# A change to a kernel

A Trainium2 kernel in Tile for eight cores. Each change is traced through the code before it is run; then its result is given, and at the end why.

## The inputs

From the reference program:

~~~python
D_MODEL = 1024
BATCH = 1
SEQ = 256
DEPTH = 2
CTX_LEN = 256
GRID_W = 64
N_MIXERS = 2
FFN_DIM = 2816
N_FOURIER_GROUPS = 4
FOURIER_GROUP_DIM = D_MODEL // N_FOURIER_GROUPS
RET_HEADS = 4
RET_QK_DIM = D_MODEL // RET_HEADS
RET_V_DIM = 2 * D_MODEL // RET_HEADS
RET_QK_TOTAL = RET_HEADS * RET_QK_DIM
RET_V_TOTAL = RET_HEADS * RET_V_DIM
RET_IN_DIM = 2 * RET_QK_TOTAL + 2 * RET_V_TOTAL
RET_CHUNK = 128
ROPE_BASE = 10000.0
N_MOD = 9
NORM_EPS = 1e-6
N_FOURIER_LAYERS = (DEPTH + N_MIXERS - 1) // N_MIXERS
N_RET_LAYERS = DEPTH // N_MIXERS
kernel_name = "hybrid_fourier_retention_prefix_dit"
_drawn_inputs = setup_float32
def setup_float32(seed: int = 0) -> dict:
    key = jax.random.key(0)
    ks = jax.random.split(key, 16)
    f32 = jnp.float32
    base_rate = -np.log(1.0 - 2.0 ** (-5.0 - np.arange(RET_HEADS, dtype=np.float32)))
    base_rate = jnp.asarray(base_rate, dtype=f32)
    return {
        "x": jax.random.normal(ks[0], (BATCH, SEQ, D_MODEL), f32),
        "c": jax.random.normal(ks[1], (BATCH, D_MODEL), f32),
        "ctx": jax.random.normal(ks[2], (BATCH, CTX_LEN, D_MODEL), f32),
        "c_ctx": jax.random.normal(ks[3], (D_MODEL,), f32),
        "ada_w": jax.random.normal(ks[4], (DEPTH, D_MODEL, N_MOD * D_MODEL), f32) * (0.5 * D_MODEL ** -0.5),
        "ada_b": jax.random.normal(ks[5], (DEPTH, N_MOD * D_MODEL), f32) * 0.01,
        "norm_g": 1.0 + 0.02 * jax.random.normal(ks[6], (DEPTH, 3, D_MODEL), f32),
        "final_g": 1.0 + 0.02 * jax.random.normal(ks[7], (D_MODEL,), f32),
        "ffn_w_gate": jax.random.normal(ks[8], (DEPTH, 2, D_MODEL, FFN_DIM), f32) * D_MODEL ** -0.5,
        "ffn_w_up": jax.random.normal(ks[9], (DEPTH, 2, D_MODEL, FFN_DIM), f32) * D_MODEL ** -0.5,
        "ffn_w_down": jax.random.normal(ks[10], (DEPTH, 2, FFN_DIM, D_MODEL), f32) * FFN_DIM ** -0.5,
        "four_w": jax.random.normal(ks[11], (N_FOURIER_LAYERS, D_MODEL, D_MODEL), f32) * D_MODEL ** -0.5,
        "four_b": jax.random.normal(ks[12], (N_FOURIER_LAYERS, D_MODEL), f32) * 0.01,
        "ret_w_in": jax.random.normal(ks[13], (N_RET_LAYERS, D_MODEL, RET_IN_DIM), f32) * D_MODEL ** -0.5,
        "ret_w_out": jax.random.normal(ks[14], (N_RET_LAYERS, RET_V_TOTAL, D_MODEL), f32) * RET_V_TOTAL ** -0.5,
        "ret_decay": base_rate * (1.0 + 0.05 * jax.random.normal(ks[15], (N_RET_LAYERS, 2, RET_HEADS), f32)),
    }
def setup_float32(seed=0):
    import zlib
    import numpy as np
    out = dict(_drawn_inputs(seed))
    spreads = {}
    factors = {'ada_b': 3.777, 'norm_g': 5.184, 'final_g': 7.761, 'four_b': 40.283}
    for name, (base, spread) in spreads.items():
        noise = np.random.default_rng([zlib.crc32(name.encode()), seed]).standard_normal(out[name].shape)
        drawn = base * np.exp(spread * noise) if base else spread * noise
        out[name] = __import__('jax').numpy.asarray(drawn.astype(out[name].dtype))
    for name, factor in factors.items():
        out[name] = (out[name] * factor).astype(out[name].dtype)
    return out
def setup_inputs():
    return {k: jnp.asarray(v).astype(jnp.bfloat16) for k, v in setup_float32(0).items()}
~~~

## The kernel

This version passes the check below. Parts that the changes do not touch are left out, as marked.

~~~python
import math
import numpy as np
import ml_dtypes
import concourse.bass as bass
from concourse import mybir
BF = mybir.dt.bfloat16
F32 = mybir.dt.float32
U16 = mybir.dt.uint16
I32 = mybir.dt.int32
ALU = mybir.AluOpType
ACT = mybir.ActivationFunctionType
AX = mybir.AxisListType
ALLC = ("core_a", "core_b", "hbm")
GROUPS = [list(range(8))]
EPS = 1e-6
RS_WINDOW = 5.0
AG_WINDOW = 1.6
def input_shard_spec():
    return {
        "c": (None, ALLC),
        "c_ctx": (ALLC,),
        "ada_w": (None, ALLC, None),
# ... lines 23 to 46 left out
    def __init__(self, s, t0, n, tag, name):
        self.s, self.t0, self.n, self.tag, self.name = s, t0, n, tag, name
        self.nh = n // 128
        self.pay = n + 2 + 2 * self.nh
def kernel(tc, ins, outs):
    with tc.manual_schedule(
        engines={
            mybir.EngineType.PE,
            mybir.EngineType.DVE,
            mybir.EngineType.Activation,
            mybir.EngineType.SP,
        }
    ):
        emit(tc, ins, outs)
def emit(tc, ins, outs):
# ... lines 62 to 65 left out
    L = Str(0, 0, 256, "0", "lat")
    C = Str(1, 0, 256, "1", "ctx")
    H = [Str(0, 0, 128, "h0", "lat"), Str(0, 128, 128, "h1", "ctx")]
    with (
        tc.sbuf_pool(name="w", bufs=1) as wp,
        tc.sbuf_pool(name="act", bufs=2) as ap_,
        tc.psum_pool(name="pgu", bufs=2) as pgu,
        tc.psum_pool(name="pdn", bufs=2) as pdn,
        tc.psum_pool(name="pm", bufs=2) as pm,
    ):
        NCST = 128 + 2 * 512 + 512
        cst = wp.tile([128, NCST], BF, name="cst")
        rows0 = wp.tile([24, 128], BF, name="rows0")
        rows = wp.tile([32, 128], BF, name="rows")
        cpt = wp.tile([128, 2], BF, name="cpt")
        xn = [wp.tile([128, 2, 1024], BF, name=f"xn{s}", tag=f"xw{s}") for s in range(2)]
        xin = [wp.tile([128, 2, 128], BF, name=f"xin{s}") for s in range(2)]
        wg = [[wp.tile([128, 8, 352], BF, name=f"wg{l}{j}", tag="wg", bufs=2) for j in range(2)] for l in range(2)]
        wu = [[wp.tile([128, 8, 352], BF, name=f"wu{l}{j}", tag="wu", bufs=2) for j in range(2)] for l in range(2)]
        wd = [[wp.tile([128, 3, 1024], BF, name=f"wd{l}{j}", tag="wd", bufs=2) for j in range(2)] for l in range(2)]
        wf = wp.tile([128, 8, 128], BF, name="wf")
        scr = wp.tile([128, 2, 512], F32, tag="xw0", name="scr0")
        scr2 = wp.tile([128, 2, 512], F32, tag="xw1", name="scr2")
        wvo = wp.tile([128, 8, 256], BF, tag="xw0", name="wvo")
        wo = wp.tile([128, 2, 1024], BF, tag="xw1", name="wo")
        dec = wp.tile([128, 2], BF, name="dec")
        ADA = {"0": (0, 0, 2), "A": (0, 2, 5), "B": (0, 5, 9), "C": (1, 0, 9)}
        adk0 = wp.tile([128, 2 * 1024], BF, name="adk0")
        adkA = wp.tile([128, 3 * 1024], BF, tag="wr", name="adkA")
        adkB = wp.tile([128, 4 * 1024], BF, tag="adk", name="adkB")
        adkC = wp.tile([128, 9 * 1024], BF, tag="adk", name="adkC")
        wr = wp.tile([128, 8, 4, 256], BF, tag="wr", name="wr")
# ... lines 98 to 105 left out
        def load(out_ap, in_ap, dep=None):
            i = nc.sync.dma_start(out=out_ap, in_=in_ap)
            if dep is not None:
                tc.add_manual_dep(i.ins, dep.ins.name, sync_dep, reason="load window")
            return i
        Q = []
        def put(us, out_ap, in_ap):
            Q.append((us, out_ap, in_ap))
        def pump(dep, budget):
            while Q and Q[0][0] <= budget:
                us, o_, i_ = Q.pop(0)
                load(o_, i_, dep)
                dep = None
                budget -= us
        def put_ada(g):
            l, m0, m1 = ADA[g]
            for m in range(m0, m1):
                put(0.78, adk[g][:, (m - m0) * 1024 : (m - m0 + 1) * 1024], ins["ada_w"][l][:, m * 1024 : m * 1024 + 1024])
        def put_gu(l, j, which):
            w, name = ((wg, "ffn_w_gate"), (wu, "ffn_w_up"))[which]
            src = ins[name][l, j].rearrange("(k p) f -> p k f", p=128)
            for h in range(2):
                put(1.07, w[l][j][:, 4 * h : 4 * h + 4, :], src[:, 4 * h : 4 * h + 4, :])
        def put_down(l, j):
            src = ins["ffn_w_down"][l, j]
            for k in range(2):
                put(0.78, wd[l][j][:, k, :], src[128 * k : 128 * k + 128, :])
            put(0.59, wd[l][j][0:96, 2, :], src[256:352, :])
        def put_x(s):
            src = ins[("x", "ctx")[s]][0].rearrange("(t p) d -> p t d", p=128)
            for h in range(2):
                put(0.78, xn[s][:, h, :], src[:, h, :])
        rows_zero = wp.tile([128, 1], BF, name="rows_zero")
# ... lines 139 to 144 left out
        dummy = wp.tile([128, 1], BF, name="dummy")
# ... lines 146 to 155 left out
        ones = wp.tile([128, 1], BF, name="ones")
        nc.vector.memset(ones[:], 1.0)
        zero = wp.tile([128, 1], BF, name="zero")
        nc.vector.memset(zero[:], 0.0)
        dif = wp.tile([128, 2, 256], BF, name="dif")
        nc.gpsimd.iota(
            dif[:], [[-128, 2], [1, 256]], base=0, channel_multiplier=-1, allow_small_or_imprecise_dtypes=True
        )
        difT = dif[:].rearrange("p t i -> p (t i)")
        blank = wp.tile([128, 256], BF, name="blank")
        nc.gpsimd.memset(blank[:], 0.0)
        def warm(n):
            ps = pm.tile([128, 256], F32, tag="m", name="ps_warm")
            for _ in range(n):
                nc.tensor.matmul(ps[:], blank[:, 0:128], blank[:], skip_group_check=True)
        st = {}
        rowT = wp.tile([128, 32], F32, name="rowT")
        xT = [wp.tile([128, 256], F32, name=f"xT{s}") for s in range(2)]
        mod = wp.tile([128, 2, 9, 2], F32, name="mod")
        gsc = wp.tile([128, 2, 3, 2], F32, name="gsc")
        shb = wp.tile([128, 2, 3, 2], BF, name="shb")
        def finish_mod(l, m):
            j, kind = divmod(m, 3)
            if kind == 0:
                nc.vector.tensor_copy(shb[:, l, j, :], mod[:, l, m, :])
            elif kind == 1:
                g = rowT[:, 18 + 3 * l + j : 19 + 3 * l + j]
                nc.vector.tensor_scalar(gsc[:, l, j, :], mod[:, l, m, :], 1.0, g, ALU.add, ALU.mult)
            elif j != 1:
                nc.vector.tensor_scalar(mod[:, l, m, :], mod[:, l, m, :], 0.5, None, ALU.mult)
        def ada_matmuls(g, mid=None):
            l, m0, m1 = ADA[g]
            n = m1 - m0
            ps = pm.tile([128, 8, n, 2], F32, tag="m", name="ps_adk")
            for m in range(n):
                for r in range(8):
                    c0 = m * 1024 + r * 128
                    nc.tensor.matmul(ps[:, r, m, :], adk[g][:, c0 : c0 + 128], cps[:])
            if mid is not None:
                mid()
            raw = ap_.tile([128, 8, n * 4], U16, tag="adas", name="adas", bufs=1)
            i = nc.vector.tensor_copy(raw[:].bitcast(F32), ps[:].rearrange("p r m s -> p r (m s)"))
            return raw, i
        def exchange(raw, rec, stream, **pattern):
            with tc.collective(replica_groups=GROUPS, shared_outs=[rec], sems=1, stream=stream) as cc:
                (recv,) = cc.sems
                inc = cc.remote_dma_broadcast_einops(rec, raw, remote_sem=recv, **pattern)
                cc.wait_inc(recv, inc, acquire=[rec])
        GATHER = dict(repeat="R p f -> S p R f")
        A2A = dict(rearrange="R p S f -> S p R f")
        def ada_partial(g, mid=None):
            raw, i = ada_matmuls(g, mid)
            rec = ap_.tile(list(raw.shape), U16, tag="adar", name="adar", bufs=1)
            exchange(raw[:], rec[:], "ada", **A2A)
            return rec
        def ada_finish(g, rec):
            l, m0, m1 = ADA[g]
            n = m1 - m0
            tot = ap_.tile([128, n, 2], F32, tag="adat", name="adat", bufs=1)
            nc.vector.tensor_reduce(
                tot[:].rearrange("p m s -> p (m s)"),
                rec[:].bitcast(F32).rearrange("p r c -> p c r"),
                AX.X,
                ALU.add,
            )
            bias = rowT[:, 9 * l + m0 : 9 * l + m1].unsqueeze(2).to_broadcast([128, n, 2])
            nc.vector.tensor_tensor(mod[:, l, m0:m1, :], tot[:], bias, ALU.add)
            for m in range(m0, m1):
                finish_mod(l, m)
        def ev_tile(S):
            return ap_.tile([128, 8, S.pay], U16, bufs=2 if S.n == 256 else 1, tag=f"every{S.tag}", name="every")
        def broadcast(S, raw):
            e = ev_tile(S)
            exchange(raw[:], e[:], S.name, **GATHER)
            return e[:].bitcast(BF)
        def all_to_all(S, send, dep, w=RS_WINDOW):
            rec = ap_.tile([128, 8, S.n], BF, bufs=1, tag=f"rec{S.tag[-1]}", name="rec")
            exchange(send[:], rec[:], S.name, **A2A)
            pump(dep, w)
            return rec
        class Gather:
            def __init__(self, S, l, j, both=False, split=False):
                self.S, self.split = S, split
                s, x = S.s, xT[S.s][:, S.t0 : S.t0 + S.n]
                self.raw = ap_.tile([128, S.pay], U16, tag=f"pay{S.tag}", name="pay")
                pay = self.raw[:].bitcast(BF)
                self.sq = ap_.tile([128, S.n], BF, tag=f"sq{S.tag}", name="sq")
                nc.vector.tensor_copy(pay[:, S.n : S.n + 2], shb[:, l, j, 0:2] if both else shb[:, l, j, s : s + 1].to_broadcast([128, 2]))
                nc.scalar.activation(out=self.sq[:], in_=x, func=ACT.Square)
                self.dep = nc.vector.tensor_scalar(pay[:, 0 : S.n], x, gsc[:, l, j, s : s + 1], None, ALU.mult)
                if split:
                    self.ev = ap_.tile(
                        [128, 8, S.n + 2], U16, bufs=2 if S.n == 256 else 1, tag=f"every{S.tag}", name="every"
                    )
                    exchange(self.raw[:, 0 : S.n + 2], self.ev[:], S.name, **GATHER)
            def send(self, w):
                S = self.S
                ps = pm.tile([128, S.nh], F32, tag="m", name="ps_ssq")
                for h in range(S.nh):
                    nc.tensor.matmul(ps[:, h : h + 1], self.sq[:, 128 * h : 128 * h + 128], ones[:])
                if self.split:
                    ssq = ap_.tile([128, 2 * S.nh], U16, tag=f"ssq{S.tag}", name="ssq")
                    dep = nc.vector.tensor_scalar(ssq[:].bitcast(F32), ps[:], 128.0 * EPS, None, ALU.add)
                    rec = ap_.tile([128, 8, 2 * S.nh], U16, tag=f"ssr{S.tag}", name="ssr")
                    exchange(ssq[:], rec[:], "ssq" + S.name, **GATHER)
                    st["ssq", S.tag] = rec
                    pump(dep, w)
                    return self.ev[:].bitcast(BF)
                dep = nc.vector.tensor_scalar(
                    self.raw[:, S.n + 2 :].bitcast(F32), ps[:], 128.0 * EPS, None, ALU.add
                )
                e = broadcast(S, self.raw)
                pump(dep, w)
                return e
        def rsqrt_steps(outs_, x, n, tag):
            w = ap_.tile([128, 3, n], F32, tag=f"rs{tag}", name="rs")
            y, t, p = w[:, 0, :], w[:, 1, :], w[:, 2, :]
            def a():
                nc.vector.tensor_scalar(y.bitcast(I32), x.bitcast(I32), -0.5, 1597463007.0, ALU.mult, ALU.add)
            def b():
                if n <= 2:
                    for h in range(n):
                        c = slice(h, h + 1)
                        nc.vector.scalar_tensor_tensor(t[:, c], y[:, c], x[:, c], y[:, c], ALU.mult, ALU.mult)
                else:
                    nc.vector.tensor_tensor(t, y, y, ALU.mult)
                    nc.vector.tensor_tensor(t, t, x, ALU.mult)
            def c():
                nc.vector.scalar_tensor_tensor(p, t, -10.0 / 3.0, t, ALU.add, ALU.mult)
            def d():
                for o_ in outs_:
                    nc.vector.scalar_tensor_tensor(o_, p, 5.0, y, ALU.add, ALU.mult)
            return a, b, c, d
        def rsqrt(outs_, x, n, tag):
            for f in rsqrt_steps(outs_, x, n, tag):
                f()
        def ssq_total(S, ev):
            q = ap_.tile([128, S.nh], F32, tag=f"q{S.tag}", name="q")
            rec = st.pop(("ssq", S.tag), None)
            src = ev[:, :, S.n + 2 :] if rec is None else rec[:]
            src = src.bitcast(F32).rearrange("p r h -> p h r")
            nc.vector.tensor_reduce(q[:], src, AX.X, ALU.add)
            return q
        def inv_rms(S, q, f32=False, bf=True):
            r = ap_.tile([128, S.nh], F32, tag=f"r{S.tag}", name="r") if f32 else None
            rb = ap_.tile([128, S.nh], BF, tag=f"rb{S.tag}", name="rb") if bf else None
            rsqrt([t[:] for t in (rb, r) if t is not None], q[:], S.nh, S.tag)
            return r, rb
        def rms_rows(S, rb):
            rr = ap_.tile([128, S.n + 1], F32, tag=f"rr{S.tag}", bufs=1, name="rr")
            nc.vector.memset(rr[:, S.n : S.n + 1], 1.0)
            ps = pm.tile([128, S.n], F32, tag="m", name="ps_r")
            for h in range(S.nh):
                nc.tensor.matmul(
                    ps[:, 128 * h : 128 * h + 128], rb[:, h : h + 1].to_broadcast([128, 128]), ident
                )
            nc.scalar.copy(rr[:, 0 : S.n], ps[:])
            return rr
        FT = ((0, 128), (128, 128), (256, 96))
        def proj(ps, w, ev, n):
            for k in range(8):
                nc.tensor.matmul(ps, w(k), ev[:, k, 0:n], start=k == 0, stop=k == 7)
        def run(hooks, *key):
            if hooks and key in hooks:
                hooks[key]()
        def ffn_in(S, l, j, ev, hooks=None, rb=None, gates_first=False):
            n = S.n
            a = ap_.tile([128, 3, n], BF, tag=f"a{S.tag}", bufs=1, name="a")
            rr = None
            early = rb is not None
            if rb is None:
                rb = inv_rms(S, ssq_total(S, ev))[1]
            pgs, pus = {}, {}
            def gate(i):
                f0, fn = FT[i]
                pgs[i] = pgu.tile([128, n + 1], F32, tag="g", name="pg")
                proj(pgs[i][0:fn, :], lambda k: wg[l][j][:, k, f0 : f0 + fn], ev, n + 1)
            def up(i):
                f0, fn = FT[i]
                pus[i] = pgu.tile([128, n + 1], F32, tag="u", name="pu")
                proj(pus[i][0:fn, :], lambda k: wu[l][j][:, k, f0 : f0 + fn], ev, n + 1)
            tgs, sgs = {}, {}
            def silu(i):
                fn = FT[i][1]
                tg = ap_.tile([128, n + 1], F32, tag=f"tg{n}", name="tg")
                sgs[i] = ap_.tile([128, n], BF, tag=f"sg{n}", name="sg", bufs=3)
                nc.vector.tensor_tensor(tg[0:fn, :], pgs[i][0:fn, :], rr[0:fn, :], ALU.mult)
                nc.scalar.activation(
                    out=sgs[i][0:fn, :], in_=tg[0:fn, 0:n], func=ACT.Silu, bias=tg[0:fn, n : n + 1]
                )
            for i, (f0, fn) in enumerate(FT):
                if i not in pgs:
                    gate(i)
                if i == 0 and (n == 256 or early):
                    rr = rms_rows(S, rb)
                    if gates_first:
                        gate(1)
                        silu(0)
                        gate(2)
                        silu(1)
                run(hooks, "g", i)
                up(i)
                if i == 0 and not (n == 256 or early):
                    rr = rms_rows(S, rb)
                run(hooks, "m", i)
                if i not in sgs:
                    silu(i)
                run(hooks, "s", i)
                tu = ap_.tile([128, n + 1], F32, tag=f"tu{n}", name="tu")
                nc.vector.tensor_tensor(tu[0:fn, :], pus[i][0:fn, :], rr[0:fn, :], ALU.mult)
                run(hooks, "t", i)
                nc.vector.scalar_tensor_tensor(
                    a[0:fn, i, :], tu[0:fn, 0:n], tu[0:fn, n : n + 1], sgs[i][0:fn, :], ALU.add, ALU.mult
                )
                run(hooks, "a", i)
                if gates_first and i == 0:
                    silu(2)
            return a
        def ffn_out(S, l, j, a, hooks=None):
            n = S.n
            send = ap_.tile([128, 8, n], BF, tag=f"send{S.tag[-1]}", name="send", bufs=1)
            cp = [pdn.tile([128, 2, n], F32, tag="d", name="pd") for q in range(2)]
            cp += [pgu.tile([128, 2, n], F32, tag=t, name="pd") for t in "gu"]
            def mm(q, e, i, order=None):
                d = 2 * q + e
                f0, fn = FT[i]
                nc.tensor.matmul(
                    cp[q][:, e, :],
                    wd[l][j][0:fn, i, 128 * d : 128 * d + 128],
                    a[0:fn, i, :],
                    start=order == 0,
                    stop=order == 1,
                    skip_group_check=True,
                )
            for q in range(3):
                for e in range(2):
                    mm(q, e, 0, 0 if e == 0 else None)
                    mm(q, e, 1)
                if q == 1:
                    run(hooks, "o", 0)
            for q in range(3):
                for e in range(2):
                    mm(q, e, 2, 1 if e else None)
                if q == 1:
                    nc.vector.tensor_copy(send[:, 2:4, :], cp[1][:])
                    run(hooks, "o", 1)
                else:
                    nc.scalar.copy(send[:, 2 * q : 2 * q + 2, :], cp[q][:])
            run(hooks, "o", 2)
            for e in range(2):
                for i in range(3):
                    mm(3, e, i, 0 if e + i == 0 else 1 if e + i == 3 else None)
            dep = nc.scalar.copy(send[:, 6:8, :], cp[3][:])
            run(hooks, "o", 3)
            return send, dep
        def rs(S, l, j, a, hooks=None, w=RS_WINDOW):
            st["rec", S.tag] = all_to_all(S, *ffn_out(S, l, j, a, hooks), w)
        def add_terms(S, l, j):
            t, s = S.tag, S.s
            x = xT[s][:]
            gate = mod[:, l, 6 * j + 2, s : s + 1]
            def a1():
                rec = st["rec", t]
                st["s1", t] = ap_.tile([128, 4, 256], BF, tag=f"s1{t}", name="s1", bufs=1)
                nc.vector.tensor_tensor(st["s1", t][:], rec[:, 0:4, :], rec[:, 4:8, :], ALU.add)
            def a2():
                st["s2", t] = ap_.tile([128, 2, 256], BF, tag=f"s2{t}", name="s2", bufs=1)
                nc.vector.tensor_tensor(st["s2", t][:], st["s1", t][:, 0:2, :], st["s1", t][:, 2:4, :], ALU.add)
            def a3(e):
                nc.vector.scalar_tensor_tensor(x, st["s2", t][:, e, :], gate, x, ALU.mult, ALU.add)
            return a1, a2, lambda: a3(0), lambda: a3(1)
        def gather(S, l, j, both=False, split=False):
            def f():
                st["g", S.tag] = Gather(S, l, j, both, split)
            return f
        def send(S, w=AG_WINDOW):
            def f():
                ev[S.tag] = st["g", S.tag].send(w)
            return f
        def seq(*fs):
            def f():
                for g in fs:
                    g()
            return f
        lg = wp.tile([128, 4], F32, name="lg")
        nlgb = wp.tile([128, 1], F32, name="nlgb")
        masks = wp.tile([128, 4, 256], BF, name="masks")
        mb, me0, me1, me2 = scr[:, 0, :], scr[:, 1, :], scr2[:, 0, :], scr2[:, 1, :]
        def masks_pre0():
            nc.vector.tensor_scalar(lg[:, 2:4], dec[:], -1.0, None, ALU.mult)
            nc.vector.tensor_tensor(lg[:, 0:2], lg[:, 2:4], dec[:], ALU.min)
            nc.vector.tensor_scalar(nlgb[:], lg[:, 1:2], -1.0, None, ALU.mult)
            nc.vector.tensor_scalar(lg[:, 2:4], lg[:, 0:2], 256.0, None, ALU.mult)
        def masks_pre1():
            nc.vector.tensor_scalar(mb, difT, 0.0, lg[:, 1:2], ALU.min, ALU.mult)
            nc.vector.tensor_scalar(me0, difT, 0.0, lg[:, 0:1], ALU.max, ALU.mult)
        def masks_pre2():
            nc.vector.tensor_tensor(me0, me0, mb, ALU.subtract)
        def masks_exp0():
            nc.scalar.activation(out=me0, in_=me0, func=ACT.Exp)
        def masks_exp():
            nc.scalar.activation(out=me1, in_=difT, func=ACT.Exp, scale=lg[:, 0:1], bias=lg[:, 2:3])
            nc.scalar.activation(out=me2, in_=difT, func=ACT.Exp, scale=nlgb[:], bias=lg[:, 3:4])
        def masks_post0():
            for h in range(2):
                blk = me0[:, 256 * h + 128 * h : 256 * h + 128 * h + 128]
                nc.vector.tensor_tensor(blk, blk, ident, ALU.add)
            nc.vector.tensor_scalar(
                masks[:, 0:2, :].rearrange("p h t -> p (h t)"), me0, 1.0 / 16.0, None, ALU.mult
            )
        def masks_post1():
            nc.vector.tensor_tensor(me1, me1, me2, ALU.add)
            nc.vector.tensor_scalar(
                masks[:, 2:4, :].rearrange("p h t -> p (h t)"), me1, 1.0 / 16.0, None, ALU.mult
            )
        cps = wp.tile([128, 2], BF, name="cps")
        nc.scalar.activation(out=cps[:], in_=cpt[:], func=ACT.Silu)
        warm(11)
        raw0, first = ada_matmuls("0")
        rec0 = ap_.tile([128, 8, 8, 8], U16, tag="adar0", name="adar0", bufs=1)
        exchange(raw0[:].rearrange("p r c -> p (r c)"), rec0[:].rearrange("p s r c -> p s (r c)"), "ada", **GATHER)
        put_gu(0, 0, 1)
        put_down(0, 0)
        put_x(1)
        put_ada("A")
        pump(first, 100.0)
        pid = nc.sync.partition_id()
        my = bass.ds(pid * 128, 128)
        for s, n in enumerate(("x", "ctx")):
            load(xin[s][:], ins[n][0].rearrange("(t p) d -> p t d", p=128)[:, :, my])
        load(rows[0:18, :], ins["ada_b"][:, :].rearrange("l (m x) -> (l m) x", m=9)[:, my])
        load(rows[18:24, :], ins["norm_g"][:, :, :].rearrange("l j d -> (l j) d")[:, my])
        load(rows[24:25, :], ins["final_g"][:].unsqueeze(0))
        load(rows[25:26, :], ins["four_b"][:, :])
        put_ada("B")
        pump(None, 100.0)
        put(1.46, wf[:], ins["four_w"][0].rearrange("(k p) e -> p k e", p=128))
        put(0.78, cst[:, 128:1152], table[:, 128:1152])
        put_gu(0, 1, 0)
        last = Q.pop()
        put_ada("C")
        Q.append(last)
        put_gu(0, 1, 1)
        put_down(0, 1)
        put_gu(1, 0, 0)
        put_gu(1, 0, 1)
        put_down(1, 0)
        wri = ins["ret_w_in"][0].rearrange("(k p) f -> p k f", p=128)
        head = pid // 2
        def put_wr(t, c0):
            for h in range(2):
                put(0.78, t[:, 4 * h : 4 * h + 4, :], wri[:, 4 * h : 4 * h + 4, bass.ds(c0, 256)])
# ... lines 508 to 518 left out
        def natural(S):
            s = S.s
            pst = [(pm if s else pdn).tile([128, 4, 256], BF, tag="m" if s else "d", name="ps_x") for _ in range(2)]
# ... lines 522 to 526 left out
            q = ap_.tile([128, 2], F32, tag=f"q{S.tag}", name="q")
            for h in range(2):
                junk = ap_.tile([128, 1024], BF, tag="junk", name="junk", bufs=1)
                nc.scalar.activation(out=junk[:], in_=xn[s][:, h, :], func=ACT.Square, accum_out=q[:, h : h + 1])
            return pst, q
        def natural_r(S, q):
            rb = ap_.tile([128, S.nh], BF, tag=f"rb{S.tag}", name="rb")
            eps = lambda: nc.vector.tensor_scalar(q[:], q[:], 1024.0 * EPS, None, ALU.add)
            return rb, [eps, *rsqrt_steps([rb[:]], q[:], S.nh, S.tag)]
        def first_ev(S, pst, steps):
            e = ev_tile(S)
            eb = e[:].bitcast(BF)
            for k in range(8):
                src, g = pst[k % 2][:, k // 2, :], gf[:, k, S.s : S.s + 1]
                if k % 2:
                    nc.scalar.activation(out=eb[:, k, 0:256], in_=src, func=ACT.Copy, scale=g)
                else:
                    nc.vector.tensor_scalar(eb[:, k, 0:256], src, g, None, ALU.mult)
                if k == 0:
                    nc.vector.tensor_copy(eb[:, :, 256:257], sh0[:, :, S.s : S.s + 1])
                if k % 2 == 0 and steps:
                    steps.pop(0)()
            while steps:
                steps.pop(0)()
            return eb
        ps = pm.tile([128, 24], BF, tag="m", name="ps_rows")
        nc.tensor.transpose(ps[:], rows0[:], cst[0:24, 0:24])
        rowT0 = wp.tile([128, 24], F32, name="rowT0")
# ... lines 555 to 557 left out
        warm(8)
        rb, steps = natural_r(L, q)
        tot0 = wp.tile([128, 8, 2, 2], F32, name="tot0")
        nc.vector.tensor_reduce(
# ... lines 562 to 570 left out
        gf = wp.tile([128, 8, 2], F32, name="gf")
# ... lines 572 to 575 left out
        ev = {"0": first_ev(L, pst, steps)}
        masks_pre0()
        def own_rows():
            ps = pm.tile([128, 32], BF, tag="m", name="ps_rows")
            nc.tensor.transpose(ps[:], rows[:], cst[0:32, 0:32])
            nc.vector.tensor_copy(rowT[:], ps[:])
            nc.vector.tensor_copy(fg[:], rowT[:, 24:25])
            nc.vector.tensor_scalar(rowT[:, 18:24], rowT[:, 18:24], 12.0, None, ALU.mult)
        def own_x(s):
            ps = pm.tile([128, 2, 128], BF, tag="m", name="ps_x")
            for h in range(2):
                nc.tensor.transpose(ps[:, h, :], xin[s][:, h, :], ident)
            nc.scalar.copy(xT[s][:], ps[:].rearrange("p h t -> p (h t)"))
        wcs = wp.tile([128, 8, 2, 128], BF, name="wcs")
        def fold_four():
            for t in range(2):
                for v, tab, pool, tag in ((0, ctab, pm, "m"), (1, stab, pdn, "d")):
                    ps = pool.tile([128, 4, 128], F32, tag=tag, name="ps_w")
                    for b in range(2):
                        nc.tensor.matmul(
                            ps[:], tab[:, b, 128 * t : 128 * t + 128], wf[:, b::2, :], start=b == 0, stop=b == 1
                        )
                    if v == 0:
                        nc.scalar.copy(wcs[:, t::2, 0, :], ps[:])
                    else:
                        nc.vector.tensor_scalar(wcs[:, t::2, 1, :], ps[:], -1.0, None, ALU.mult)
        def ctx_natural():
            st["pst"], st["qc"] = natural(C)
        def ctx_ev():
            st["rbc"], steps = natural_r(C, st["qc"])
            ev["1"] = first_ev(C, st["pst"], steps)
        def ada_part(g, mid=None):
            def f():
                st["ada", g] = ada_partial(g, mid)
            return f
        def four_r(S):
            e = ev[S.tag]
            st["zr", S.tag], _ = inv_rms(S, ssq_total(S, e), f32=True, bf=False)
            sh16 = ap_.tile([128, 8, 1], BF, tag=f"sh16{S.tag}", name="sh16")
            nc.vector.tensor_scalar(sh16[:], e[:, :, 256:257], 16.0, None, ALU.mult)
            st["sh16", S.tag] = sh16
        fgb = wp.tile([128, 128], F32, name="fgb")
        gd = wp.tile([128, 128], BF, name="gd")
        xhl = ap_.tile([128, 2, 256], BF, tag="xhl", name="xhl", bufs=1)
        fg = wp.tile([128, 1], BF, name="fg")
        def final_gain():
            ps = pm.tile([128, 128], F32, tag="m", name="ps_fg")
            nc.tensor.matmul(ps[:], fg[:].to_broadcast([128, 128]), ident)
            nc.scalar.mul(fgb[:], ps[:], 12.0)
        def final_gate():
            nc.vector.tensor_scalar(gd[:], ident, mod[:, 1, 8, 0:1], None, ALU.mult)
        def four_bias(S):
            s = S.s
            bg = ap_.tile([128, 1], F32, tag=f"bg{s}", name="bg")
            nc.vector.tensor_tensor(bg[:], mod[:, 0, 5, s : s + 1], rowT[:, 25:26], ALU.mult)
            nc.vector.tensor_scalar(xT[s][:], xT[s][:], bg[:], None, ALU.add)
        def spread(Y, l, j, l2, j2, extra=None, both=False, w=AG_WINDOW):
            t1, t2, t3, t4 = add_terms(Y, l, j)
            h = {
                ("t", 0): t1,
                ("a", 0): t2,
                ("s", 1): t3,
                ("t", 1): t4,
                ("a", 1): gather(Y, l2, j2, both),
                ("t", 2): send(Y, w),
            }
            for k, (before, fs) in (extra or {}).items():
                h[k] = seq(*fs, h[k]) if before and k in h else seq(h[k], *fs) if k in h else seq(*fs)
            return h
        def finish(g):
            return lambda: ada_finish(g, st["ada", g])
        a = ffn_in(
            L,
            0,
            0,
            ev["0"],
            {
                ("a", 2): seq(masks_pre1, masks_pre2),
            },
            rb=rb,
            gates_first=True,
        )
        rs(
            L,
            0,
            0,
            a,
            {
                ("o", 0): seq(ctx_natural, ctx_ev),
                ("o", 3): seq(ada_part("A"), own_rows, lambda: own_x(0), lambda: own_x(1)),
            },
            w=6.45,
        )
        a = ffn_in(
            C,
            0,
            0,
            ev["1"],
            spread(
                L,
                0,
                0,
                0,
                1,
                {("g", 0): (True, [finish("A")]), ("m", 0): (True, [final_gain]), ("m", 1): (True, [ada_part("B")])},
                w=2.4,
            ),
            rb=st["rbc"],
        )
        rs(
            C,
            0,
            0,
            a,
            {("o", 0): seq(finish("B"), lambda: four_bias(L)), ("o", 3): lambda: four_r(L)},
            w=2.9,
        )
        fold_four()
        def four_z(S):
            s, e = S.s, ev[S.tag]
            z = ap_.tile([128, 2, 256], BF, tag=f"z{s}", bufs=1, name="z")
            r = st["zr", S.tag]
            ps = [pdn.tile([128, 256], F32, tag="d", name="pz") for _ in range(2)]
            for h, ks in ((0, (0, 2, 4, 6)), (1, (0, 2, 4, 6)), (0, (1, 3, 5, 7)), (1, (1, 3, 5, 7))):
                for k in ks:
                    nc.tensor.matmul(
                        ps[h][:],
                        e[:, k, 128 * h : 128 * h + 128],
                        wcs[:, k, :, :].rearrange("p v e -> p (v e)"),
                        start=k == 0,
                        stop=k == 7,
                    )
            for h in range(2):
                nc.scalar.activation(out=z[:, h, :], in_=ps[h][:], func=ACT.Copy, scale=r[:, h : h + 1])
            return z
        def four_y(S, z):
            s, sh16 = S.s, st["sh16", S.tag]
            py = pm.tile([128, 256], F32, tag="m", name="py")
            for h in range(2):
                nc.tensor.matmul(py[:], z[:, h, 0:128], ctab[:, h, :], start=h == 0, stop=False)
                nc.tensor.matmul(py[:], z[:, h, 128:256], stab[:, h, :], start=False, stop=False)
                if h == 0:
                    for k in range(8):
                        nc.tensor.matmul(py[:, 0:1], wcs[:, k, 0, :], sh16[:, k, :], start=False, stop=False)
            nc.tensor.matmul(py[:, 0:1], wcs[:, 0, 0, :], zero[:], start=False, stop=True)
            return py
        def four_add(S, py):
            s = S.s
            nc.vector.scalar_tensor_tensor(xT[s][:], py[:], mod[:, 0, 5, s : s + 1], xT[s][:], ALU.mult, ALU.add)
            gather(S, 0, 2, split=S.s == 0)()
        masks_exp0()
        zl = four_z(L)
        seq(*add_terms(C, 0, 0))()
        gather(C, 0, 1, split=True)()
        py = four_y(L, zl)
        send(C, 0.0)()
        four_add(L, py)
        send(L, 8.0)()
        four_bias(C)
        ada_part("C", lambda: four_r(C))()
        masks_exp()
        zc = four_z(C)
        rb = inv_rms(L, ssq_total(L, ev["0"]))[1]
        nc.scalar.activation(out=dummy[:], in_=rows_zero[:], func=ACT.Silu)
        a = ffn_in(
            L,
            0,
            1,
            ev["0"],
            {("g", 0): lambda: four_add(C, four_y(C, zc)), ("s", 1): send(C, 5.0), ("a", 2): masks_post0},
            rb=rb,
        )
        rs(L, 0, 1, a, {("o", 1): seq(masks_post1, finish("C"))})
        a = ffn_in(C, 0, 1, ev["1"], spread(L, 0, 1, 1, 0))
        rs(C, 0, 1, a)
        wv = wr[:, :, 2, :]
        wsum = wp.tile([128, 8, 2], F32, name="wsum")
        wmean = wp.tile([128, 8], F32, name="wmean")
        def sum_v(k0, k1):
            def f():
                for k in range(k0, k1):
                    for i, w in enumerate((wv, wvo)):
                        junk = ap_.tile([128, 1024], BF, tag="junk", name="junk", bufs=1)
                        nc.scalar.activation(
                            out=junk[:, 0:256], in_=w[:, k, :], func=ACT.Copy, accum_out=wsum[:, k, i : i + 1]
                        )
            return f
        def mean_v():
            nc.vector.tensor_tensor(wmean[:], wsum[:, :, 0], wsum[:, :, 1], ALU.add)
            nc.vector.tensor_scalar(wmean[:], wmean[:], 1.0 / 512.0, None, ALU.mult)
        def centre_v(k0, k1):
            for k in range(k0, k1):
                nc.vector.tensor_scalar(wv[:, k, :], wv[:, k, :], wmean[:, k : k + 1], None, ALU.subtract)
        a = ffn_in(
            L,
            1,
            0,
            ev["0"],
            spread(C, 0, 1, 1, 0, {("s", 0): (False, [sum_v(0, 2)]), ("a", 2): (False, [final_gate, sum_v(2, 3)])}),
        )
        rs(L, 1, 0, a)
        a = ffn_in(
            C,
            1,
            0,
            ev["1"],
            spread(L, 1, 0, 1, 1, {("s", 0): (False, [sum_v(3, 5)]), ("a", 2): (False, [sum_v(5, 6)])}, both=True),
        )
        rs(C, 1, 0, a)
        sum_v(6, 8)()
        def v_row():
            e = ev["0"]
            ps = pm.tile([2, 256], F32, tag="m", name="ps_vb")
            for k in range(8):
                nc.tensor.matmul(ps[:], e[:, k, 256:258], wv[:, k, :], start=k == 0, stop=k == 7)
            row = ap_.tile([2, 256], BF, tag="vbrow", name="vbrow")
            nc.scalar.copy(row[:], ps[:])
            return row
        def v_bias(row):
            both = pm.tile([128, 2, 256], F32, tag="m", name="ps_vbb")
            for s in range(2):
                nc.tensor.matmul(both[:, s, :], ident[0:2, s : s + 1].to_broadcast([2, 128]), row[:])
            vb = ap_.tile([128, 2, 256], F32, tag="vb", bufs=1, name="vb")
            nc.scalar.copy(vb[:], both[:])
            return vb
        def v_matmuls(S, pool, tags):
            e, both = ev[S.tag], []
            for h in range(2):
                ps = pool.tile([128, 256], F32, tag=tags[h], name="ps_v")
                for k in range(8):
                    nc.tensor.matmul(
                        ps[:], e[:, k, 128 * h : 128 * h + 128], wv[:, k, :], start=k == 0, stop=k == 7
                    )
                both.append(ps)
            return both
        def v_evac(v, both, r, vb):
            for h in range(2):
                nc.vector.scalar_tensor_tensor(v[:, h, :], both[h][:], r[:, h : h + 1], vb, ALU.mult, ALU.add)
        def head_proj(S, which):
            both = []
            for half in range(2):
                ps = pgu.tile([128, 257], F32, tag="gu"[half], name="ps_h")
                proj(ps[:], lambda k: wr[:, k, which, 128 * half : 128 * half + 128], ev[S.tag], 257)
                both.append(ps)
            return both
        def scaled(ps, rr, nm):
            t = ap_.tile([128, 257], F32, tag=nm, name="t" + nm)
            nc.vector.tensor_tensor(t[:], ps[:], rr[:], ALU.mult)
            return t
        def biased(ps, rr, nm):
            both = ap_.tile([128, 2, 256], BF, tag=nm, bufs=1, name=nm)
            for i, p in enumerate(ps):
                t = scaled(p, rr, ("tg256", "tu256")[i])
                nc.scalar.activation(out=both[:, i, :], in_=t[:, 0:256], func=ACT.Identity, bias=t[:, 256:257])
            return both
        def rotate(b, nm):
            t1, t2 = b[:, 0, :], b[:, 1, :]
            o_ = ap_.tile([128, 2, 256], BF, tag=nm, bufs=1, name=nm)
            tmp = [ap_.tile([128, 256], BF, tag=f"rot{i}", name=f"rot{i}", bufs=1) for i in range(4)]
            for i, (t, tab) in enumerate(((t1, cosT), (t2, sinT), (t2, cosT), (t1, sinT))):
                nc.vector.tensor_tensor(tmp[i][:], t, tab, ALU.mult)
            nc.vector.tensor_tensor(o_[:, 0, :], tmp[0][:], tmp[1][:], ALU.subtract)
            nc.vector.tensor_tensor(o_[:, 1, :], tmp[2][:], tmp[3][:], ALU.add)
            return o_
        r, rb = inv_rms(L, ssq_total(L, ev["0"]), f32=True)
        pq = head_proj(L, 0)
        rr = rms_rows(L, rb)
        mean_v()
        bq = biased(pq, rr, "bq")
# ... lines 845 to 863 left out
        gl = ap_.tile([128, 2, 256], BF, tag="gl", bufs=1, name="gl")
        for h in range(2):
            t = scaled(pg[h], rr, ("tg256", "tu256")[h])
            nc.scalar.activation(out=gl[:, h, :], in_=t[:, 0:256], func=ACT.Silu, bias=t[:, 256:257])
        rc, rbc = inv_rms(C, ssq_total(C, ev["1"]), f32=True)
        vl = ap_.tile([128, 2, 256], BF, tag="v0", bufs=1, name="v")
        v_evac(vl, pv, r, vb[:, 0, :])
        sT = ap_.tile([128, 4, 256], BF, tag="st", bufs=1, name="st")
        py = [pdn.tile([128, 256], F32, tag="d", name="ps_y") for d in range(2)]
        def scores(kk, s):
            for h in range(2):
                ps = pm.tile([128, 256], F32, tag="m", name="ps_s")
                for d in range(2):
                    nc.tensor.matmul(
                        ps[:], kk[:, d, 128 * h : 128 * h + 128], ql[:, d, :], start=d == 0, stop=d == 1
                    )
                nc.vector.tensor_tensor(sT[:, 2 * s + h, :], ps[:], masks[:, 2 * s + h, :], ALU.mult)
        def y_part(v, s, d):
            for h in range(2):
                nc.tensor.matmul(
                    py[d][:],
                    v[:, h, 128 * d : 128 * d + 128],
                    sT[:, 2 * s + h, :],
                    start=s + h == 0,
                    stop=s + h == 2,
                    skip_group_check=True,
                )
        pk = head_proj(C, 1)
        scores(kl, 0)
        rr = rms_rows(C, rbc)
        kc = biased(pk, rr, "kc")
        pv = v_matmuls(C, pgu, "gu")
        for d in range(2):
            y_part(vl, 0, d)
        vc = ap_.tile([128, 2, 256], BF, tag="v1", bufs=1, name="v")
        v_evac(vc, pv, rc, vb[:, 1, :])
        scores(kc, 1)
        zz = ap_.tile([128, 2, 256], BF, tag="zz", bufs=1, name="zz")
        ysq = ap_.tile([128, 2, 256], BF, tag="ysq", bufs=1, name="ysq")
# ... lines 903 to 907 left out
        def out_proj(t, mid=None):
            T = H[t]
            sendr = ap_.tile([128, 8, 128], BF, tag=f"send{T.tag[-1]}", name="sendr", bufs=1)
            ps = [
                (pgu, pdn)[t].tile([128, 4, 128], F32, tag="d" if t else "gu"[c], name="ps_o") for c in range(2)
            ]
            for d, c in ((0, 0), (0, 1), (1, 0), (1, 1)):
# ... lines 915 to 920 left out
                )
                if d and not c and mid is not None:
                    mid()
            if t == 0:
                nc.vector.tensor_copy(sendr[:, 0:4, :], ps[0][:])
            else:
                nc.scalar.copy(sendr[:, 0:4, :], ps[0][:])
            dep = nc.scalar.copy(sendr[:, 4:8, :], ps[1][:])
            return sendr, dep
        vrec = ap_.tile([128, 8, 4], U16, tag="vrec", name="vrec")
        def stats():
            psv = pm.tile([128, 2], F32, tag="m", name="ps_vs")
            for h in range(2):
                for d in range(2):
                    nc.tensor.matmul(
                        psv[:, h : h + 1], ysq[:, d, 128 * h : 128 * h + 128], ones[:], start=d == 0, stop=d == 1
                    )
            vraw = ap_.tile([128, 4], U16, tag="vraw", name="vraw")
            nc.vector.tensor_scalar(
                vraw[:].bitcast(F32), psv[:], 64.0 / (9.0 * 512.0), 32.0 * EPS / 9.0, ALU.mult, ALU.add
            )
            exchange(vraw[:], vrec[:], "ada", **GATHER)
        s0 = out_proj(0, stats)
        st["rec", "h0"] = all_to_all(H[0], *s0, 0.0)
        s1_ = out_proj(1)
        st["rec", "h1"] = all_to_all(H[1], *s1_)
        vs = ap_.tile([128, 4, 2], F32, tag="vs", name="vs")
        vst = vrec[:].bitcast(F32).rearrange("p (h t) c -> p h t c", t=2)
        nc.vector.tensor_tensor(vs[:], vst[:, :, 0, :], vst[:, :, 1, :], ALU.add)
        vr = ap_.tile([128, 4, 2], F32, tag="vr", name="vr")
        rsqrt([vr[:].rearrange("p h c -> p (h c)")], vs[:].rearrange("p h c -> p (h c)"), 8, "v")
        diag = ap_.tile([128, 2, 4, 128], BF, tag="diag", name="diag", bufs=1)
# ... lines 953 to 956 left out
        for t in range(2):
            rec = st["rec", H[t].tag]
            ps = pm.tile([128, 128], F32, tag="m", name="ps_ro")
            for r_ in range(8):
# ... lines 961 to 969 left out
        def final_send(T):
            rec = st["rec", T.tag]
            ps = pm.tile([128, 128], F32, tag="m", name="ps_f")
            for i in range(2):
                nc.tensor.matmul(ps[:], xhl[:, i, T.t0 : T.t0 + 128], ident, start=i == 0, stop=False)
            for r_ in range(8):
                nc.tensor.matmul(ps[:], rec[:, r_, :], gd[:], start=False, stop=r_ == 7)
            raw = ap_.tile([128, 130], U16, tag=f"payf{T.tag}", name="payf")
            junk = ap_.tile([128, 128], F32, tag="junkf", name="junkf")
            sq = ap_.tile([128, 1], F32, tag=f"sqf{T.tag}", name="sqf")
            nc.scalar.activation(out=junk[:], in_=ps[:], func=ACT.Square, accum_out=sq[:])
            nc.vector.tensor_tensor(raw[:, 0:128].bitcast(BF), ps[:], fgb[:], ALU.mult)
            nc.vector.tensor_scalar(raw[:, 128:130].bitcast(F32), sq[:], 128.0 * EPS, None, ALU.add)
            e = ap_.tile([128, 8, 130], U16, tag=f"evf{T.tag}", name="evf")
            exchange(raw[:], e[:], T.name, **GATHER)
            return e
        def final_out(T, e):
            q = ap_.tile([128, 1], F32, tag=f"q{T.tag}", name="q")
            nc.vector.tensor_reduce(q[:], e[:, :, 128:130].bitcast(F32).rearrange("p r h -> p h r"), AX.X, ALU.add)
            r, _ = inv_rms(T, q, f32=True, bf=False)
            res = ap_.tile([128, 8, 128], BF, tag=f"s1{T.tag[-1]}", name="res", bufs=1)
            eb = e[:].bitcast(BF)
            nc.vector.tensor_scalar(res[:, 0:5], eb[:, 0:5, 0:128], r[:], None, ALU.mult)
            nc.scalar.activation(out=res[:, 5:8], in_=eb[:, 5:8, 0:128], func=ACT.Copy, scale=r[:])
            nc.sync.dma_start(out=out[0, T.t0 : T.t0 + 128, :], in_=res[:].rearrange("p r d -> p (r d)"))
        def prep_h1():
            st["rbh"] = inv_rms(H[1], ssq_total(H[1], ev["h1"]))[1]
        a = ffn_in(H[0], 1, 1, ev["h0"], {("a", 2): prep_h1})
        rs(H[0], 1, 1, a)
        a = ffn_in(H[1], 1, 1, ev["h1"], rb=st["rbh"])
        send1 = ffn_out(H[1], 1, 1, a)
        st["rec", "h1"] = all_to_all(H[1], *send1)
        e0 = final_send(H[0])
        warm(6)
# ... lines 1004 to 1007 left out
~~~

## The check

Each version is built for the chip and then run in the instruction-level simulator with its race detector on. The run must end, and the outputs must be finite and agree with the reference within bounds. A version can fail by a data race, a semaphore race, a deadlock, NaN or inf, wrong values, a read of memory that it has not written, or a refusal by the build. The simulator fills memory that was never written with NaN and refuses most reads of bytes that still belong to an earlier tile. Tile gives a tile its slot at its first write; tiles of one tag take their slots in the order in which the code first writes them, while other ready work may be reordered; a deadlock over slots is found when the kernel is built.

## Change 1, to the kernel above

~~~diff
--- before.py
+++ after.py
@@ -183,7 +183,7 @@
                 nc.vector.tensor_scalar(gsc[:, l, j, :], mod[:, l, m, :], 1.0, g, ALU.add, ALU.mult)
             elif j != 1:
                 nc.vector.tensor_scalar(mod[:, l, m, :], mod[:, l, m, :], 0.5, None, ALU.mult)
-        def ada_matmuls(g, mid=None):
+        def ada_matmuls(g):
             l, m0, m1 = ADA[g]
             n = m1 - m0
             ps = pm.tile([128, 8, n, 2], F32, tag="m", name="ps_adk")
@@ -191,8 +191,10 @@
                 for r in range(8):
                     c0 = m * 1024 + r * 128
                     nc.tensor.matmul(ps[:, r, m, :], adk[g][:, c0 : c0 + 128], cps[:])
-            if mid is not None:
-                mid()
+            return ps
+        def ada_copy(g, ps):
+            l, m0, m1 = ADA[g]
+            n = m1 - m0
             raw = ap_.tile([128, 8, n * 4], U16, tag="adas", name="adas", bufs=1)
             i = nc.vector.tensor_copy(raw[:].bitcast(F32), ps[:].rearrange("p r m s -> p r (m s)"))
             return raw, i
@@ -203,8 +205,8 @@
                 cc.wait_inc(recv, inc, acquire=[rec])
         GATHER = dict(repeat="R p f -> S p R f")
         A2A = dict(rearrange="R p S f -> S p R f")
-        def ada_partial(g, mid=None):
-            raw, i = ada_matmuls(g, mid)
+        def ada_partial(g, ps=None):
+            raw, i = ada_copy(g, ada_matmuls(g) if ps is None else ps)
             rec = ap_.tile(list(raw.shape), U16, tag="adar", name="adar", bufs=1)
             exchange(raw[:], rec[:], "ada", **A2A)
             return rec
@@ -471,7 +473,7 @@
         cps = wp.tile([128, 2], BF, name="cps")
         nc.scalar.activation(out=cps[:], in_=cpt[:], func=ACT.Silu)
         warm(11)
-        raw0, first = ada_matmuls("0")
+        raw0, first = ada_copy("0", ada_matmuls("0"))
         rec0 = ap_.tile([128, 8, 8, 8], U16, tag="adar0", name="adar0", bufs=1)
         exchange(raw0[:].rearrange("p r c -> p (r c)"), rec0[:].rearrange("p s r c -> p s (r c)"), "ada", **GATHER)
         put_gu(0, 0, 1)
@@ -604,9 +606,9 @@
         def ctx_ev():
             st["rbc"], steps = natural_r(C, st["qc"])
             ev["1"] = first_ev(C, st["pst"], steps)
-        def ada_part(g, mid=None):
+        def ada_part(g, ps=None):
             def f():
-                st["ada", g] = ada_partial(g, mid)
+                st["ada", g] = ada_partial(g, ps)
             return f
         def four_r(S):
             e = ev[S.tag]
@@ -728,11 +730,13 @@
         seq(*add_terms(C, 0, 0))()
         gather(C, 0, 1, split=True)()
         py = four_y(L, zl)
+        psa = ada_matmuls("C")
         send(C, 0.0)()
         four_add(L, py)
+        ada_part("C", psa)()
         send(L, 8.0)()
         four_bias(C)
-        ada_part("C", lambda: four_r(C))()
+        four_r(C)
         masks_exp()
         zc = four_z(C)
         rb = inv_rms(L, ssq_total(L, ev["0"]))[1]
@@ -745,8 +749,10 @@
             {("g", 0): lambda: four_add(C, four_y(C, zc)), ("s", 1): send(C, 5.0), ("a", 2): masks_post0},
             rb=rb,
         )
-        rs(L, 0, 1, a, {("o", 1): seq(masks_post1, finish("C"))})
-        a = ffn_in(C, 0, 1, ev["1"], spread(L, 0, 1, 1, 0))
+        def ctx_rms():
+            st["rbc"] = inv_rms(C, ssq_total(C, ev["1"]))[1]
+        rs(L, 0, 1, a, {("o", 1): seq(ctx_rms, finish("C"))})
+        a = ffn_in(C, 0, 1, ev["1"], spread(L, 0, 1, 1, 0, {("a", 2): (False, [masks_post1])}), rb=st["rbc"])
         rs(C, 0, 1, a)
         wv = wr[:, :, 2, :]
         wsum = wp.tile([128, 8, 2], F32, name="wsum")
~~~

### Trace

1. The hunks, in order.
   - `ada_matmuls` loses `mid` and returns the PSUM tile `ps` (pool `pm`, tag "m", [128,8,n,2] F32). The evacuation moves into `ada_copy` (tag "adas", bufs=1).
   - `ada_partial(g, ps=None)` calls `ada_copy` on a given or a fresh PSUM tile. Tags "adar" and stream "ada" stay.
   - The group "0" call becomes `ada_copy("0", ada_matmuls("0"))`.
   - `ada_part` passes `ps` instead of `mid`.
   - `psa = ada_matmuls("C")` is placed right after `four_y(L, zl)`. `ada_part("C", psa)` comes after `four_add(L, py)` and before `send(L, 8.0)`. `four_r(C)` now follows `four_bias(C)`.
   - `ctx_rms` computes the context inverse rms in hook ("o",1) of `rs(L, 0, 1)`. `masks_post1` moves to ("a",2) of the following `ffn_in(C, 0, 1)`, which takes `rb=st["rbc"]`.

2. Groups "0", "A" and "B". `ada_copy("0", ada_matmuls("0"))` emits the same matmuls and then the same `tensor_copy` as before, with `n` recomputed from `ADA[g]`. For "A" and "B", `ps` is None, so `ada_partial` does both parts back to back as it did with `mid=None`. No instruction changes for these groups.

3. Shape of `psa`: for "C", n = 9, so 8 × 9 × 2 = 144 fp32, or 576 bytes per partition. This fits one 2 KiB bank. Each matmul writes [128, 2] at `ps[:, r, m, :]`, as before. The copy reads all 144 values into `raw` of [128, 8, 36] U16, which is 144 fp32 after the bitcast. The shapes agree.

4. Is `adkC` loaded, in code order, before the earlier `ada_matmuls("C")`? The old call came after `send(L, 8.0)`, whose pump might have issued part of it. The printed queue after the flush is 1.46, 0.78, 1.07, nine of 0.78 (group C), 1.07, 1.07 and so on. `rs(L,0,0)` with w=6.45 takes 1.46, 0.78, 1.07, leaving 3.14, then four C loads (3.12). The send with w=2.4 takes three more (2.34). `rs(C,0,0)` with w=2.9 takes the last two (1.56), then 1.07, and stops with 0.27. All nine loads are issued before `fold_four()`. Lines 508 to 518 and most of 555 to 575 are left out; on the printed lines the source is written first.

5. `adkC` shares tag "adk" with `adkB`, declared without a `bufs` override in a pool of one. `adkB` is last read in `ada_part("B")` at ("m",1) of `ffn_in(C,0,0)`. PE reaches that long before `psa`, so the weight slot adds no new wait.

6. PSUM slots around `psa`. The pool is `tc.psum_pool(name="pm", bufs=2)` and every tile below has tag "m", so there are two slots. The first writes in code order are:
   - `py` in `four_y(L, zl)`: slot one, read only by `four_add(L, py)`;
   - `psa`: slot two, read only by `ada_copy` inside `ada_part("C", psa)()`;
   - `ps_ssq` inside `send(C, 0.0)`: the third tile, needing one of the two slots back.

   `four_z(L)` uses `pdn`, while `add_terms(C, 0, 0)` and `gather(C, 0, 1, split=True)` take no PSUM tile. Earlier "m" tiles, those of `fold_four` and `rms_rows` among them, have their last uses earlier in the code. They are released and give no third slot.

7. Who frees a slot for `ps_ssq`? Its first write is `nc.tensor.matmul(ps[:, h : h + 1], self.sq[...], ones[:])` on PE. `py` is freed only after the DVE instruction `nc.vector.scalar_tensor_tensor(xT[s][:], py[:], ...)` in `four_add(L, py)`. `psa` is freed only after the DVE `tensor_copy` of `ada_copy`. Both lines stand after `send(C, 0.0)()`.

8. Can DVE reach either of them? In `send(C, 0.0)` the split branch puts `nc.vector.tensor_scalar(ssq[:].bitcast(F32), ps[:], 128.0 * EPS, None, ALU.add)` on DVE. That instruction reads `ps_ssq`, so it waits for the PE matmuls. The code order on DVE is ssq add, then `four_add(L)`, then the `psa` copy. In order, the cycle closes: PE ssq matmul → slot of `py` or `psa` → DVE `four_add` or copy → DVE ssq add ahead of them → PE ssq matmul.

9. Could scheduling lift `four_add(L, py)` over the ssq add? It has no data dependence on `ssq`, so a free scheduler could. The kernel however runs inside `tc.manual_schedule(engines={PE, DVE, Activation, SP})`, which names both engines of the cycle. The code is also written for a kept order: with `gates_first`, `silu(0)` is traced between `gate(1)` and `gate(2)` so that the two "g" slots turn over. The old `mid` argument likewise existed only to put `four_r(C)` before the evacuation on DVE. The Trainium skill states that the VectorE queue is strict FIFO, so nothing passes the blocked add at run time either.

10. How did the old order avoid this? `py` held slot one and `ps_ssq` of C took slot two. Its reader, the ssq add, came next; then `four_add(L)` freed `py`, and `send(L)` took a freed slot. `ps_adk` came only after that. At most two tiles lived at once. The new `psa` occupies the slot that `ps_ssq` used.

11. The rest of that block, supposing it were reached: `ada_part("C", psa)` after `four_add` frees `psa`, then `send(L)` takes a slot. `four_r(C)` reads `ev["1"]`, set by `send(C, 0.0)`, and pops `("ssq","1")`. Its sources exist under those names.

12. `ctx_rms` runs in ("o",1) of `rs(L,0,1)`. `ev["1"]` was renewed by `send(C, 5.0)` at ("s",1) of the preceding `ffn_in`, which stored a new `("ssq","1")` from the gather with `split=S.s == 0`. For C, s = 1, so that gather is not split; the ssq sits in the payload at `ev[:, :, S.n + 2 :]` and `pop` returns None. `ssq_total` handles this. `st["rbc"]` is assigned when the hook runs, before the argument `rb=st["rbc"]` is evaluated. With n = 256, `rms_rows` is placed at i = 0 either way.

13. `masks_post1` moved to ("a",2): `spread` has no such key, so it becomes `seq(*fs)`. It reads `me1` and `me2` and writes `masks[:, 2:4]`, whose only reader is `scores(kc, 1)` much later. `scr2` lives longer before `wo` takes tag "xw1"; the puts for it are in left-out lines, so only a later load start is visible.

14. Weighing. The three-tile demand on two "m" slots is met first and depends on no timing once PE and DVE keep code order. The later hunks show no fault of their own. The remaining doubt is whether the listed engines really keep code order at build; if DVE could be reordered, `four_add(L)` would free the slot and the version would likely run. The forecast is a slot deadlock, found when the kernel is built.

Verdict before the run: it deadlocks (chance of passing: 10 in 100).

### Result

The version deadlocked.

~~~text
concourse.bass_interp.DeadlockException: Deadlock detected!
Tile ps_ssq_880 (needed by I-881, InstMatmult from kernel.py::257) is waiting for a slot of tag 'm' of pool 'pm' (bufs=2); all of that tag's slots are held by ps_adk_807, py_793.
If the tiles on a line above must be live at the same time, raise bufs= for their tag or give some of them another tag.
Core 0, ins I-882, InstMatmult from kernel.py::257 deadlocked waiting for instruction I-881, InstMatmult from kernel.py::257 to start in instruction I-882
Core 0, ins I-884, InstTensorScalarPtr from kernel.py::260 deadlocked waiting for instruction I-882, InstMatmult from kernel.py::257 to complete in instruction I-884
Core 0, ins I-884, InstTensorScalarPtr from kernel.py::260 deadlocked waiting for instruction I-881, InstMatmult from kernel.py::257 to complete in instruction I-884
Core 0, ins I-889, InstRemoteDMABroadcastHostgenTriggerAnt from kernel.py::204 deadlocked waiting for instruction I-884, InstTensorScalarPtr from kernel.py::260 to complete in instruction I-889
Core 0, ins I-890, InstRemoteWaitInc from kernel.py::205 deadlocked waiting for instruction I-889, InstRemoteDMABroadcastHostgenTriggerAnt from kernel.py::204 to complete in instruction I-890
Core 0, ins I-891, InstTensorScalarPtr from kernel.py::726 deadlocked waiting for instruction I-884, InstTensorScalarPtr from kernel.py::260 to start in instruction I-891
Core 0, ins I-894, InstTensorCopy from kernel.py::245 deadlocked waiting for instruction I-891, InstTensorScalarPtr from kernel.py::726 to start in instruction I-894
Core 0, ins I-895, InstActivation from kernel.py::246 deadlocked waiting for instruction I-891, InstTensorScalarPtr from kernel.py::726 to complete in instruction I-895
Core 0, ins I-896, InstTensorScalarPtr from kernel.py::247 deadlocked waiting for instruction I-891, InstTensorScalarPtr from kernel.py::726 to complete in instruction I-896
Core 0, ins I-896, InstTensorScalarPtr from /op
~~~

## Trying a fix

Steps 6 to 8 found this fault: `ps_adk_807` (`psa`) and `py_793` hold both slots of tag "m" that `ps_ssq_880` needs; I-891, `four_add(L, py)`, waits behind I-884. A repair can house `psa` elsewhere; tag "g" of `pgu` is idle there, keeping the early matmuls.

~~~diff
--- before.py
+++ after.py
@@ -184,8 +184,8 @@
             elif j != 1:
                 nc.vector.tensor_scalar(mod[:, l, m, :], mod[:, l, m, :], 0.5, None, ALU.mult)
-        def ada_matmuls(g):
+        def ada_matmuls(g, pool=pm, tag="m"):
             l, m0, m1 = ADA[g]
             n = m1 - m0
-            ps = pm.tile([128, 8, n, 2], F32, tag="m", name="ps_adk")
+            ps = pool.tile([128, 8, n, 2], F32, tag=tag, name="ps_adk")
             for m in range(n):
                 for r in range(8):
@@ -731,5 +731,5 @@
         gather(C, 0, 1, split=True)()
         py = four_y(L, zl)
-        psa = ada_matmuls("C")
+        psa = ada_matmuls("C", pgu, "g")
         send(C, 0.0)()
         four_add(L, py)
~~~

With `psa` in `pgu`, only `py` and `ps_ssq` share the two "m" slots, as before. The 576 bytes fit a "g" bank, earlier "g" tiles have been read, and `ada_copy` frees `psa` before `gate(0)`. No bank is added to the eight. The remaining risk is the later `masks_post1`, which holds `scr2` past the send in ("t", 2); a likely `wo` load would only wait for it. A pass is expected. Chance of passing: 88 in 100.

The patched version passed the check.

The run confirms that the moved matmuls and the later hunks pass together once `psa` leaves tag "m"; no run tested a hunk alone, and the patched version was not run on a chip. The patch cures the fault and keeps every part of the change. Its cost is that a later "g" tile of `ffn_in(L, 0, 1)` also depends on the copy in `ada_copy`. The forecast's word on the `wo` load is a guess at left-out lines.

## Why change 1 failed

A tile takes its slot at its first write, as the text under the check says, while the scheduled engines keep code order, as `tc.manual_schedule` and the "to start" lines of the message show. In the passing kernel `ps_adk` was first written after `send(L, 8.0)()`, when `four_add(L, py)` had already freed `py`, so no more than two "m" tiles were live.

On a chip. The build stops while the instructions are being ordered, so no program exists and nothing reaches a chip.

The trace in hindsight. Steps 6 to 8 decided it. Step 12 is false in "which stored a new `("ssq","1")`": for C, `split=S.s == 0` is False, so `send(C, 5.0)` stores no such entry, and the trace itself goes on to say that the pop returns None. The doubt left in step 14, whether DVE keeps code order, is settled by the "to start" waits between DVE instructions. Steps 4 and 13 touched left-out load lines; the verdict did not rest on them. The patched version keeps the later hunks and passed the check.

To carry over. When a PSUM tile's first write is moved earlier under a kept engine order, count the live tiles of its tag at each next first write. Where they fill the tag's slots, check that at least one holder's release does not itself wait, through data or through the kept order of an engine, for the write that wants the slot.
